# A change to a kernel

A Trainium2 kernel in Tile. Each change is traced through the code before it is run; then its result is given, and at the end why.

## The inputs

From the reference program:

~~~python
D_MODEL = 1024
BATCH = 1
SEQ = 512
DEPTH = 2
CHUNK = 64
MEM_LEN = 256
Q_BLOCK = 128
RMS_EPS = 1e-6
NEG_INF = -1e30
FOX_HEAD_DIM = 64
FOX_HEADS = (D_MODEL // 2) // FOX_HEAD_DIM
DIFF_QK_DIM = 64
DIFF_V_DIM = 2 * DIFF_QK_DIM
DIFF_HEADS = (D_MODEL // 2) // DIFF_V_DIM
ATTN_IN_WIDTH = 3 * FOX_HEADS * FOX_HEAD_DIM + FOX_HEADS + DIFF_HEADS * (4 * DIFF_QK_DIM + DIFF_V_DIM)
MLSTM_HEADS = 4
MLSTM_V_DIM = D_MODEL // MLSTM_HEADS
MLSTM_QK_DIM = MLSTM_V_DIM // 2
MLSTM_CONV = 4
MLSTM_IN_WIDTH = 2 * MLSTM_HEADS * MLSTM_QK_DIM + 2 * MLSTM_HEADS * MLSTM_V_DIM + 2 * MLSTM_HEADS
XATTN_HEADS = 4
XATTN_HEAD_DIM = D_MODEL // XATTN_HEADS
D_FF = 256 * math.ceil(8 * D_MODEL / 3 / 256)
FFN_CONV = 3
N_EVEN = (DEPTH + 1) // 2
N_ODD = DEPTH // 2
kernel_name = "fox_diff_mlstm_convffn_hybrid"
~~~

The reference program's inputs, by name, type and shape:

~~~text
x: float32 [1, 512, 1024]
mem: float32 [1, 256, 1024]
mix_norm: float32 [2, 1024]
xattn_norm: float32 [2, 1024]
mem_norm: float32 [2, 1024]
ffn_norm: float32 [2, 1024]
attn_w_in: float32 [1, 1024, 3080]
attn_fox_bf: float32 [1, 8]
diff_lq1: float32 [1, 64]
diff_lk1: float32 [1, 64]
diff_lq2: float32 [1, 64]
diff_lk2: float32 [1, 64]
diff_subln: float32 [1, 128]
attn_w_out: float32 [1, 1024, 1024]
mlstm_w_in: float32 [1, 1024, 3080]
mlstm_conv_qk: float32 [1, 4, 1024]
mlstm_b_i: float32 [1, 4]
mlstm_b_f: float32 [1, 4]
mlstm_head_norm: float32 [1, 1024]
mlstm_w_out: float32 [1, 1024, 1024]
xattn_wq: float32 [2, 1024, 1024]
xattn_wkv: float32 [2, 1024, 2048]
xattn_wo: float32 [2, 1024, 1024]
ffn_w_up: float32 [2, 1024, 5632]
ffn_conv_w: float32 [2, 3, 5632]
ffn_conv_b: float32 [2, 5632]
ffn_w_down: float32 [2, 2816, 1024]
final_norm: float32 [1024]
~~~

## The kernel

This version passes the check below. Parts that the changes do not touch are left out, as marked.

~~~python
import math
import numpy as np
import concourse.bass as bass
import concourse.tile as tile
from concourse import mybir
from concourse.masks import make_identity
F32 = mybir.dt.float32
F32R = mybir.dt.float32r
I32 = mybir.dt.int32
AF = mybir.ActivationFunctionType
ALU = mybir.AluOpType
AX = mybir.AxisListType
P = 128
SEQ = 512
# ... lines 15 to 17 left out
DFF = 2816
NPAIR = DFF // P
CHUNKS = [(0, 4), (4, 4), (8, 4), (12, 4), (16, 6)]
SEVEN = (4, 5, 6, 7, 8, 9, 10, 11, 12, 13, 14, 15, 16, 17, 18, 19, 20, 21)
# ... lines 22 to 28 stand in the diff
BIG = 1e30
OFF = 16
BANKS = {"s": ("s", 2), "b": ("s", 2), "w": ("w", 2), "t": ("w", 2)}
FOX_Q, FOX_K, FOX_V, FOX_F, DIF_Q, DIF_K, DIF_V = 0, 512, 1024, 1536, 1544, 2056, 2568
# ... lines 33 to 42 left out
class Item:
    def __init__(self, fn, dur, deps, prio, take, free, chain, pre, after, order, load, st):
        self.fn, self.dur, self.deps, self.prio, self.st = fn, dur, list(deps), prio, st
        self.take, self.free, self.chain, self.pre, self.after = take, free, chain, pre, after
        self.order, self.load = [o for o in order if o is not None], load
        self.ready = None
class Plan:
# ... lines 50 to 53 left out
        self.res = {k: [0.0] * n for k, n in res.items()}
        self.banks = {b: 0.0 for b in range(4) if b not in hold}
        self.res["acc"] = self.banks.values()
    def add(self, fn, dur=0.0, deps=(), prio=None, take=(), free=(), chain=(), pre=(), after=0.0, order=(), load=(), st=None):
        it = Item(fn, dur, [d for d in deps if d is not None], len(self.items) if prio is None else prio, take, free, chain, pre, after, order, load, st)
        it.n = len(self.items)
        self.items.append(it)
        return it
    def run(self):
        todo = sorted(self.items, key=lambda i: (i.prio, i.n))
        eng, t = self.eng, self.t
        while todo:
# ... lines 66 to 83 left out
            for r in pick.take:
                if r == "acc":
                    b = min(self.banks, key=self.banks.get)
                    del self.banks[b]
                    pick.st.setdefault("banks", []).append(b)
                else:
                    self.res[r].remove(min(self.res[r]))
# ... lines 91 to 101 left out
            pick.fn()
            for r in pick.free:
                if r == "acc":
                    self.banks[pick.st["banks"].pop(0)] = u
                else:
# ... lines 107 to 113 stand in the diff
        self.deps = [d for d in deps if d is not None]
        self.take, self.free = take, free
        self.end = None
        self.narrow, self.block = False, None
class Sched:
    def __init__(self, **res):
        self.tasks = []
        self.slots = {r: [0.0] * n for r, n in res.items()}
        self.turn = {r: 0 for r in res}
    def add(self, eng, dur, fn, deps, prio, take=(), free=(), lat=0.25):
        t = Task(eng, dur, fn, deps, prio, take, free, lat)
        t.n = len(self.tasks)
        self.tasks.append(t)
        return t
    def slot(self, r):
        s = self.slots[r]
        if r == "acc":
            return min(range(len(s)), key=lambda i: s[i])
        return self.turn[r] % len(s)
    def run(self):
        order = sorted(self.tasks, key=lambda t: (t.prio, t.n))
# ... lines 135 to 194 left out
class Builder:
# ... lines 196 to 199 left out
    def nm(self, s):
# ... lines 201 to 206 left out
    def til(self, pool, tag, shape=(P, 512), dtype=F32, bufs=None):
        return pool.tile(list(shape), dtype, tag=tag, name=self.nm(tag), bufs=bufs or 2)
# ... lines 209 to 212 left out
        tag, bufs = BANKS[tag]
        return self.til(self.aux, tag, bufs=bufs)
    def acc_bank(self, b):
        return self.til(self.acc, f"acc{b}", bufs=1)
    def parts(self, off=0):
# ... lines 218 to 220 left out
    def weight(self, src, cols=1024, off=0):
        raw, hi, lo = self.weight_tiles(off)
# ... lines 223 to 227 left out
    def split(self, hi, lo, v):
        self.nc.scalar.copy(hi, v)
        self.sub(lo, v, hi)
    def mm3(self, out, wh, wl, xh, xl, first, last, parts=False):
        mm = self.nc.tensor.matmul
        mm(out, wh, xh, start=first, stop=False, skip_group_check=parts)
        mm(out, wh, xl, start=False, stop=False, skip_group_check=parts)
        mm(out, wl, xh, start=False, stop=last, skip_group_check=parts)
    def proj(self, src, xh, xl, n=SEQ, nk=KB8):
        wh, wl = self.weight(src, nk * P)
        self.turn4 += 1
        ps = self.acc_bank(self.turn4 % 4)
# ... lines 240 to 243 left out
    def p_proj(self, pl, src, xs, evac, chain, deps=(), kdeps=None, edeps=(), prio=None, n=SEQ, nk=KB8, order=None, etake=(), per=2, eorder=(), load=(), off=0):
        order = order or list(range(nk))
        st = {}
        last = None
        cuts = list(range(0, nk, per)) + ([nk - 1] if per == 2 and nk > 6 else [])
        for c, e in zip(cuts, cuts[1:] + [nk]):
            ks = order[c:e]
            def fn(c=c, ks=ks):
                if c == 0:
                    st["w"] = self.weight(src, nk * P, off)
                    st["ps"] = self.acc_bank(st["banks"][0])
                (wh, wl), (xh, xl) = st["w"], xs()
                for j, k in enumerate(ks):
                    s = slice(k * P, (k + 1) * P)
                    self.mm3(st["ps"][:, :n], wh[:, s], wl[:, s], xh[k][:, :n], xl[k][:, :n], c + j == 0, c + j == nk - 1)
# ... lines 259 to 267 left out
    def p_proj_tok(self, pl, src, xs, ntok, evac, deps=(), kdeps=None, edeps=(), prio=None, n=512, etake=(), ready=None):
        st = {}
        last = None
        per = 1024 // n
        for k in range(KB8):
            def fn(k=k):
                c, k2 = divmod(k, per)
                if k2 == 0:
                    st["w"] = ready if ready and c == 0 else self.weight(src[c], off=0 if n == 512 else 48)
                if k == 0:
                    st["ps"] = [self.acc_bank(b) for b in st["banks"]]
                (wh, wl), (xh, xl) = st["w"], xs()
                mm = self.nc.tensor.matmul
                ws = slice(k2 * n, (k2 + 1) * n)
                for t in range(ntok):
                    ps = st["ps"][t][:, :n]
                    ts = slice(t * P, (t + 1) * P)
                    mm(ps, xh[k][:, ts], wh[:, ws], start=(k == 0), stop=False)
                    mm(ps, xh[k][:, ts], wl[:, ws], start=False, stop=False)
                    mm(ps, xl[k][:, ts], wh[:, ws], start=False, stop=(k == 7))
            first = k % per == 0
            last = pl.add(
                fn, 3 * ntok * MM * n / 512, [*deps, last, *(kdeps or {}).get(k, [])], prio,
                take=(("acc",) * ntok if k == 0 else ()) + (("wt",) if first else ()),
                free=("wt",) if k % per == per - 1 else (), pre=(("A", 0.95), ("D", 1.14)) if first else (), st=st,
            )
        return [
            pl.add(
                lambda t=t: evac(t, st["ps"][t][:, :n]), 0, [last, *edeps], prio, take=etake if t == 0 else (), free=("acc",),
                chain=(("A", 0.1 + 0.4 * n / 512), ("D", 0.07 + 0.6 * n / 512)), st=st,
            )
            for t in range(ntok)
        ]
    def p_norm(self, pl, state, n, done, scale, eps, fin, deps=(), prio=None, after=0.0, fdeps=(), chain=(("A", 0.5),)):
        st = {}
# ... lines 303 to 308 left out
    def x_norm(self, pl, prio=0, after=0.0, deps=()):
# ... lines 310 to 312 left out
    def xs(self):
        return self.xh, self.xl
    def p_out(self, pl, src, mixed, kdeps, gain, gi, order, prio, reload=False, order0=None):
# ... lines 316 to 326 left out
    def evac_tok(self, ps, r, hi, lo):
        nc = self.nc
        nc.scalar.activation(hi, ps, AF.Identity, scale=r)
        nc.vector.scalar_tensor_tensor(out=lo, in0=ps, scalar=r, in1=hi.bitcast(F32), op0=ALU.mult, op1=ALU.subtract)
    def rsqrt_cols(self, sq, n, scale, eps):
        nt = n // P
        ps = self.bank("b")
# ... lines 334 to 345 left out
        for _ in range(3):
# ... lines 347 to 352 left out
        ps = self.bank("b")
# ... lines 354 to 360 left out
        nc.scalar.activation(y, s, AF.Sqrt, scale=1.0 / DM, bias=self.eps[:])
# ... lines 362 to 374 left out
        ps = self.bank("b")
        for i, part in enumerate((rh, rl)):
# ... lines 377 to 401 left out
        ps = st["ps"] = self.bank("s")
        for t in range(4):
            self.nc.tensor.matmul(ps[:, 2 * t : 2 * t + 2], st["sq"][:, t * P : (t + 1) * P], self.ones2[:], start=True, stop=True)
    def squares(self, k, v, n, state):
        nc = self.nc
        if k == 0:
            state["sq"] = self.til(self.sp, "sq", bufs=1)
            nc.scalar.activation(state["sq"][:, :n], v, AF.Square)
        else:
            tmp = self.til(self.sp, "sqt", bufs=2)
            nc.scalar.activation(tmp[:, :n], v, AF.Square)
            nc.vector.tensor_tensor(out=state["sq"][:, :n], in0=state["sq"][:, :n], in1=tmp[:, :n], op=ALU.add)
    def gained(self, k, v, g, hi, lo):
        nc = self.nc
        nc.scalar.activation(hi, v, AF.Identity, scale=g)
# ... lines 417 to 428 left out
    def xadd(self, m, ps, reload=False):
# ... lines 430 to 432 left out
    def constants(self):
# ... lines 434 to 436 left out
        self.onesr = cp.tile([P, P], F32R, name="ones")
        self.ones = self.onesr[:].bitcast(F32)
# ... lines 439 to 448 left out
        ps = self.acc_bank(0)
        for _ in range(WARM):
# ... lines 451 to 455 left out
        raw = self.til(self.sp, "gw", (P, 8, m), bufs=1)
# ... lines 457 to 459 left out
        for a, hi, lo, n in [(p[0], p[1], p[2] - p[3], p[3]) for p in parts]:
# ... lines 461 to 464 left out
    def p_gate(self, pl, weights, w, evac, kdeps=None, edeps=(), prio=0):
        st = {}
        last = None
        for k in range(KB8):
            def fn(k=k):
                if k == 0:
                    st["g"] = weights()
                    st["ps"] = self.bank("w")
                mm = self.nc.tensor.matmul
                mm(st["ps"][:w, :], st["g"][:, k, :], self.xh[k][:], start=(k == 0), stop=False)
                mm(st["ps"][:w, :], st["g"][:, k, :], self.xl[k][:], start=False, stop=(k == 7))
            last = pl.add(fn, 2 * MM, [last, *(kdeps or {}).get(k, [])], prio, take=("w",) if k == 0 else ())
        return pl.add(lambda: evac(st["ps"]), 0, [last, *edeps], prio, free=("w",), chain=(("A", 0.5), ("D", 0.6), ("D", 0.6), ("D", 0.4)))
    def gate_rows(self, out, ps, hi, lo, n, bias):
        nc = self.nc
        t = self.til(self.sp, "sqt")[:n, :]
        nc.scalar.copy(t, ps[lo : lo + n, :])
        nc.vector.tensor_tensor(out=t, in0=ps[hi : hi + n, :], in1=t, op=ALU.add)
        nc.vector.tensor_tensor(out=t, in0=t, in1=self.rb[:n, :], op=ALU.mult)
        nc.vector.tensor_scalar(out=out, in0=t, scalar1=self.col(bias)[:n, :], scalar2=None, op0=ALU.add)
    def load_vec(self):
# ... lines 486 to 492 stand in the diff
        nc.vector.tensor_scalar(out=w, in0=e, scalar1=1.0, scalar2=None, op0=ALU.add)
        nc.scalar.activation(l, w, AF.Ln)
        nc.vector.tensor_scalar(out=w, in0=w, scalar1=-1.0, scalar2=None, op0=ALU.add)
# ... lines 496 to 499 left out
        nc.vector.tensor_tensor_scan(out=f, data0=self.ones[:h, 0:1].to_broadcast([h, SEQ]), data1=z, initial=0.0, op0=ALU.mult, op1=ALU.add)
        return f
    def split_rows(self, pool, *rows):
        t = pool.tile([P, SEQ], F32R, name=self.nm("rows"))
        self.nc.gpsimd.memset(t[:].bitcast(F32), 0.0)
        for n, v in enumerate(rows):
            h = v.shape[0]
            hi, lo = t[64 * n : 64 * n + h, :], t[64 * n + 32 : 64 * n + 32 + h, :]
            self.nc.scalar.copy(hi, v)
            part = self.til(self.sp, "sqt")
            self.nc.scalar.copy(part[:h, :], hi.bitcast(F32))
            self.nc.vector.tensor_tensor(out=lo, in0=v, in1=part[:h, :], op=ALU.subtract)
        return t
    def bcast_row(self, rows, c):
        ps = self.bank("b")
# ... lines 515 to 519 left out
        nc, mp = self.nc, self.mp
# ... lines 521 to 530 left out
    def k_parts(self, ps, par):
        nc, mp = self.nc, self.mp
        tk = self.til(mp, "tmp")
# ... lines 534 to 544 left out
    def p_qk(self, pl, dq, dk, par, kdeps, edeps, prio):
        st = {}
        q = self.p_proj(
            pl, dq, self.xs, lambda ps: st.update(q=self.q_parts(ps)), (("D", 0.66), ("A", 0.52), ("D", 0.6), ("D", 0.6)), load=(("A", 0.52),),
            kdeps=kdeps, edeps=edeps, prio=prio, etake=("qk",),
        )
        k = self.p_proj(
            pl, dk, self.xs, lambda ps: st.update(k=self.k_parts(ps, par)), (("D", 0.6), ("A", 0.52), ("D", 0.6), ("D", 0.6)), load=(("A", 1.56),),
            kdeps=kdeps, edeps=edeps, prio=prio, eorder=[q],
        )
        return st, [q, k]
    def p_soft(self, pl, st, s, i, bias, deps, prio):
        nc, mp = self.nc, self.mp
        n = P * (i + 1)
        nn = max(n, 256)
        res = {}
        def score():
            qa, (ka, kb) = st["q"][s], st["k"][s]
            ps = self.bank("s")
            b = bias()
            qs = qa[:, i * P : (i + 1) * P]
            nc.tensor.matmul(ps[:, :nn], qs, ka[:, :nn], start=True, stop=False)
            nc.tensor.matmul(ps[:, :nn], qs, kb[:, :nn], start=False, stop=True)
            e = res["e"] = self.x[self.turns % 8]
            self.turns += 1
            sm = res["sm"] = self.til(self.sp, "sm", (P, 4), bufs=12)
            nc.vector.tensor_tensor_reduce(
                out=e[:, :n], in0=ps[:, :n], in1=b, scale=1.0, scalar=3.0e38, op0=ALU.add, op1=ALU.min, accum_out=sm[:, 0:1]
            )
        def expo():
            e, sm = res["e"], res["sm"]
            nc.scalar.activation(e[:, :n], e[:, :n], AF.Exp, scale=-1.0, bias=sm[:, 0:1], accum_out=sm[:, 1:2])
            nc.vector.reciprocal(out=sm[:, 2:3], in_=sm[:, 1:2])
        a = pl.add(score, 2 * MM * nn / 512, deps, prio, take=("s", "e"), free=("s",), chain=(("D", 0.07 + 0.54 * n / 512),))
        b = pl.add(expo, 0, [a], prio, chain=(("A", 0.3 + 0.4 * n / 512), ("D", 0.08)))
        return res, a, b
    def p_turn(self, pl, res, i, pt, deps, prio):
        n = (i + 1) / 4
        return pl.add(
            lambda: self.turn(res["e"], i, pt["t"]), 0.43 * n, deps, prio, take=("w",), free=("w", "e"), chain=(("A", 0.1 + 0.4 * n),) if i % 2 else (("D", 0.07 + 0.54 * n),)
        )
    def turn(self, e, i, pt):
        nc = self.nc
        ps = self.bank("t")
        for j in range(i + 1):
            nc.tensor.transpose(ps[:, j * P : (j + 1) * P], e[:, j * P : (j + 1) * P], self.ident[:])
        n = min(i + 1, 3)
        copy = nc.scalar.copy if i % 2 else nc.vector.tensor_copy
        copy(pt[:].rearrange("p (a b) -> p a b", b=512)[:, :n, i * P : (i + 1) * P], ps[:, : n * P].rearrange("p (a b) -> p a b", b=P))
        if i == 3:
            nc.vector.tensor_copy(pt[:, 1024:1152], ps[:, 384:512])
    def weigh(self, v, cols, pt):
        ps = self.bank("w")
        for j in range(4):
            at = 1024 if j == 3 else 640 * j
            self.nc.tensor.matmul(ps[:, j * P : 512], v[j][:, cols], pt[:, at : at + 512 - j * P], start=(j == 0), stop=(j == 3))
        return ps
    def p_values(self, pl, src, n, edeps, prio, kdeps=None, ready=None):
        out = [None] * 4
        def evac(t, ps):
            out[t] = self.til(self.mp, "v", bufs=8)
            self.nc.scalar.activation(out[t][:, :n], ps, AF.Identity, scale=self.r[:, t : t + 1])
        return out, self.p_proj_tok(pl, src, self.xs, 4, evac, edeps=edeps, prio=prio, kdeps=kdeps, n=n, etake=("v",), ready=ready)
    def lam(self):
# ... lines 609 to 621 left out
        nc.vector.scalar_tensor_tensor(out=le[:], in0=ln[:], scalar=1.0, in1=ly[:], op0=ALU.add, op1=ALU.mult)
        self.nlam = self.til(self.sp, "nlam", (P, 1), bufs=1)
        nc.vector.tensor_scalar(out=self.nlam[:], in0=le[:, 1:2], scalar1=le[:, 0:1], scalar2=-0.2, op0=ALU.subtract, op1=ALU.add)
    def mix0(self):
        nc, t, tc = self.nc, self.t, self.tc
        with tc.tile_pool(name="mix0", bufs=1, reuse_waits="tile") as mp:
# ... lines 628 to 633 left out
            sub8 = self.warm[:, 2:3]
            dmask = mp.tile([P, 512], F32, name="dmask")
            nc.vector.memset(dmask[:], 0.0)
            nc.vector.memset(dmask[0:64, 448:512], BIG)
            mh, ml = ([None if k in (2, 3) else mp.tile([P, SEQ], F32R, name=f"{n}{k}") for k in range(8)] for n in ("mh", "ml"))
            pl = Plan(s=2, w=2, e=8, qk=2, pt=3, ta=NTA, v=2, wt=3)
            self.state = {}
            self.turns = 0
            self.xh, self.xl = [None] * 8, [None] * 8
            self.x = [self.xp.tile([P, SEQ], F32, name=f"x{k}") for k in range(KB8)]
            gw = self.gate_weights(t["gate0"], 8, [(0, 0, 40, 8)])
            vw = self.weight_tiles()
            halves = [slice(0, 512), slice(512, 1024)]
            for k in range(KB8):
                nc.sync.dma_start(self.x[k][:], t["x"][k])
# ... lines 649 to 652 left out
            xk, sq, last, vd, sums = {}, {}, None, [], []
            for k in range(KB8):
                def gained(k=k):
                    self.xh[k] = self.til(self.xp, f"xh{k}", dtype=F32R, bufs=1)
                    self.xl[k] = self.til(self.xp, f"xl{k}", dtype=F32R, bufs=1)
# ... lines 658 to 661 left out
                xk[k] = [pl.add(gained, 0, (), 0, chain=(("A", 0.61), ("D", 0.66)), after=at)]
                c = (("A", 0.52), ("D", 0.6)) if k else (("A", 0.52),)
                last = pl.add(lambda k=k: self.first_squares(k, sq), 0, (), 0, chain=c, after=at, order=[last])
                sums.append(last)
                if k < 2:
                    def part(k=k):
# ... lines 668 to 678 left out
            norm = pl.add(inverse, 0, [last], 0.5, free=("s",), chain=(("A", 0.3), ("D", 1.2)))
            norm = pl.add(spread, 0.5, [norm], 0.5, take=("s",), free=("s",), chain=(("A", 0.5),))
# ... lines 681 to 686 left out
            def decays():
                f = self.log_sigmoid_sum(rows["z"], 8, mp, "ta", "tb", "tmp", NTA)
                rows["f"] = self.split_rows(mp, f)
            g = self.p_gate(pl, lambda: gw, 40, gates, xk, [norm], 1)
            g = pl.add(decays, 0, [g], 1, take=("ta", "ta"), free=("ta", "ta"), chain=(("A", 1.0), ("D", 4.0), ("A", 1.0), ("D", 0.6)), after=DECAY_AT)
            kd = {}
            used = []
            for h in range(4):
                p = 10 + 10 * h
                if h == 0:
                    v, ve = self.p_values(pl, t["dv"], 512, [norm], p - 1, xk, vw[1:])
                    used = []
                st, qk = self.p_qk(pl, t["dq"][h], t["dk"][h], h % 2, xk, [norm], p)
                pt = {}
                got = pl.add(lambda pt=pt: pt.update(t=self.til(mp, "pt", (P, 1536), bufs=3)), 0, qk, p + SOFT_PRIO, take=("pt",))
                ss, ts = [], []
                for i in range(4):
                    n = P * (i + 1)
                    bias = lambda n=n: dmask[:, 512 - n : 512]
                    r1, a1, b1 = self.p_soft(pl, st, 0, i, bias, qk, p + SOFT_PRIO)
                    r2, a2, b2 = self.p_soft(pl, st, 1, i, bias, qk, p + SOFT_PRIO)
                    def both(r1=r1, r2=r2, n=n):
                        e1, s1, e2, s2 = r1["e"], r1["sm"], r2["e"], r2["sm"]
                        nc.vector.tensor_tensor(out=s2[:, 3:4], in0=s2[:, 2:3], in1=self.nlam[:], op=ALU.mult)
                        nc.scalar.activation(e2[:, :n], e2[:, :n], AF.Copy, scale=s2[:, 3:4])
                        nc.vector.scalar_tensor_tensor(out=e1[:, :n], in0=e1[:, :n], scalar=s1[:, 2:3], in1=e2[:, :n], op0=ALU.mult, op1=ALU.add)
                    c = pl.add(both, 0, [b1, b2], p + SOFT_PRIO, free=("e",), chain=(("D", 0.08), ("A", 0.1 + 0.45 * n / 512), ("D", 0.07 + 0.6 * n / 512)))
                    ss += [a1, a2]
                    ts.append(self.p_turn(pl, r1, i, pt, [c, got], p + SOFT_PRIO))
                pl.add(lambda: None, 0, ss, p + SOFT_PRIO, free=("qk",))
                sq, o = {}, {}
                def weigh(h=h, pt=pt, sq=sq, o=o, v=v):
                    ps = self.weigh(v, slice(h * P, h * P + P), pt["t"])
                    o["o"] = self.til(mp, "ta", bufs=NTA)
                    sq["sq"] = self.til(mp, "tb")
                    nc.scalar.copy(o["o"][:], ps[:])
                    nc.scalar.activation(sq["sq"][:], o["o"][:], AF.Square)
                w = pl.add(weigh, 2.14, ts + ve, p + SOFT_PRIO, take=("w", "ta"), free=("w", "pt"), chain=(("A", 0.5),))
                used.append(w)
                if h == 3:
                    pl.add(lambda: None, 0, used, p + SOFT_PRIO, free=("v",))
                w = pl.add(lambda: None, 0, [w], p + SOFT_PRIO, chain=(("A", 0.52),))
                def scaled(r, rb, h=h, o=o):
                    q = o["o"]
                    nc.vector.scalar_tensor_tensor(out=q[:], in0=q[:], scalar=sub8, in1=rb[:], op0=ALU.mult, op1=ALU.mult)
                    self.split(mh[4 + h][:], ml[4 + h][:], q[:])
                f = self.p_norm(pl, sq, SEQ, (), 1.0 / P, EPS, scaled, [w], p + SOFT_PRIO, chain=(("D", 0.66),))
                kd[4 + h] = [pl.add(lambda: None, 0, [f], p + SOFT_PRIO, free=("ta",), chain=(("A", 0.52), ("D", 0.6)))]
            for p_ in range(4):
                p = 50 + 10 * p_
                if p_ % 2 == 0:
                    v, ve = self.p_values(pl, t["fv"][p_ // 2], 256, [norm], p - 1, xk)
                    used = []
                st, qk = self.p_qk(pl, t["fq"][p_], t["fk"][p_], p_ % 2, xk, [norm], p)
                ss = []
                kd[p_] = []
                items = []
                for s in range(2):
                    h = 2 * p_ + s
                    pt = {}
# ... lines 747 to 752 left out
                    got = pl.add(lambda pt=pt: pt.update(t=self.til(mp, "pt", (P, 1536), bufs=3)), 0, qk, p + SOFT_PRIO, take=("pt",))
                    items.append((h, s, pt, fb, b, got, []))
                for i in range(4):
                    n = P * (i + 1)
                    for h, s, pt, fb, b, got, ts in items:
# ... lines 758 to 763 left out
                        r1, a1, b1 = self.p_soft(pl, st, s, i, bias, qk + [b], p + SOFT_PRIO)
# ... lines 765 to 796 left out
    def p_memory(self, pl, layer, at, step, order=()):
        nc, mp = self.nc, self.memp
# ... lines 799 to 809 left out
        for k in range(KB8):
            def prep(k=k):
                both = self.til(mp, "mem", (P, 2, MEM), F32R, bufs=8)
                self.mem.append((both[:, 0, :], both[:, 1, :]))
                hi, lo = self.mem[k]
# ... lines 815 to 825 left out
    def p_fill(self, pl, layer, after, prio, blocks):
        self.fills = []
        for b in range(blocks):
            st = {}
            last = None
            for m in (2 * b, 2 * b + 1):
                for k in range(0, KB8, 4):
                    def fn(m=m, k=k, st=st):
                        if k == 0:
                            st["w"] = self.weight(self.t["xk"][layer, m], off=OFF)
                            if m % 2 == 0:
                                st["ps"] = self.acc_bank(st["banks"][0])
                        (wh, wl), (xh, xl) = st["w"], self.mems()
                        ps = st["ps"][:, m % 2 * MEM : m % 2 * MEM + MEM]
                        for j in range(k, k + 4):
                            s = slice(j * P, (j + 1) * P)
                            self.mm3(ps, wh[:, s], wl[:, s], xh[j], xl[j], j == 0, j == 7)
# ... lines 843 to 849 left out
    def xattn(self, layer):
        nc, t, tc = self.nc, self.t, self.tc
        with tc.tile_pool(name=f"xa{layer}", bufs=1, reuse_waits="tile") as mp:
# ... lines 853 to 860 left out
            norm = self.x_norm(pl, 0, deps=self.xdone[7])
# ... lines 862 to 864 left out
            for h in range(4):
                p = 10 + 10 * h
                ke = []
                for m in (2 * h, 2 * h + 1):
# ... lines 869 to 873 left out
                    if m < 2 * len(self.fills):
                        st = self.fills[m // 2]
                        ke.append(
                            pl.add(
                                lambda keys=keys, st=st, m=m: keys(st["ps"], at=m % 2 * MEM), 0, (), p, free=("acc",) if m % 2 else (), chain=kc, st=st,
                                order=ke[-1:] if m % 2 else (),
# ... lines 880 to 888 left out
                qe = []
# ... lines 890 to 901 left out
                if h % 2 == 0:
                    cs = slice(256 * h, 256 * h + 512)
                    def values(tk, ps, cs=cs):
                        self.evac_tok(ps, self.memr[:, tk : tk + 1], vh[:, tk, cs], vl[:, tk, cs])
# ... lines 906 to 928 left out
                    def turn(res=res, sl=sl, pts=pts):
                        tp = self.bank("t")
                        for j in range(2):
                            nc.tensor.transpose(tp[:, j * P : (j + 1) * P], res["e"][:, j * P : (j + 1) * P], self.ident[:])
                        self.split(pts["h"][:, :, sl], pts["l"][:, :, sl], tp[:, :MEM].rearrange("p (a b) -> p a b", b=P))
# ... lines 934 to 957 left out
    def ffn_steps(self, layer, mp):
        nc, t = self.nc, self.t
        sc = Sched(raw=3, h=3, s2=1, s4=1, a22=1, sa=3, sb=2, ra=1, hs=2, c=1, dr=2, v=1, u2=1, u3=1, act=10, acc=4, s=2, w=2)
        add = sc.add
# ... lines 962 to 969 left out
        def pe(dur, fn, deps, take=(), free=()):
# ... lines 971 to 980 left out
            def fn():
                to = raw_tile(st, tag)[:, :cols]
                nc.sync.dma_start(to.rearrange("p (a b) -> p a b", a=2) if len(src.shape) == 3 else to, src)
            return add("SP", 0.0017 * cols, fn, (), at, [(tag, st)], (), 4.0)
        def parts(st, off=0):
            st["wh"], st["wl"] = self.parts(off)
        def weight(src, cols, at, tag="raw", off=0):
# ... lines 988 to 1003 left out
        def block(src, nk, xs, at, bank, deps, steps, tag="raw", off=0):
# ... lines 1005 to 1008 left out
                def fn(c=c):
                    if c == 0:
                        st["ps"] = self.acc_bank(st["_acc"]) if bank == "acc" else self.bank(bank)
                    for k in range(c * per, (c + 1) * per):
                        self.mm3(st["ps"][:], *st["rows"](k), *xs(k), k == 0, k == nk - 1)
# ... lines 1014 to 1020 left out
            def sums():
                n["ps"] = self.bank("s")
                for i in range(4):
                    nc.tensor.matmul(n["ps"][:, 2 * i : 2 * i + 2], prev["sq"][:, i * P : (i + 1) * P], self.ones2[:], start=True, stop=True)
# ... lines 1025 to 1033 left out
        th, tl = ([mp.tile([P, 1024], F32R, name=f"t{i}{layer}{k}", tag=f"t{i}{k}") for k in range(4)] for i in "hl")
# ... lines 1035 to 1063 left out
        def tail(p, st, deps, at):
# ... lines 1065 to 1087 left out
            def hi():
# ... lines 1089 to 1093 left out
        def rows(st, at):
            def fn():
                st["hs_"] = hs2[st["_hs"]]
            return add("-", 0.0, fn, (), at, [("hs", st)])
        def plain(p, fill):
            st = {}
            at = clock[0]
            get = rows(st, at + 5.0)
            ready = []
            for j in range(2):
                b, last = block(t["up"][layer, 22 * j + p], KB8, own, clock[0], "acc", (), 2)
                last.block, b["step"] = b, (16, 32)[layer]
                def evac(j=j, b=b):
# ... lines 1107 to 1113 left out
        def seven(p, fill):
            st, sa, sb, r2, f1, f3, s2, s4, a22 = ({} for _ in range(9))
# ... lines 1116 to 1122 left out
            b1 = load(sa, "sa", up2[p][:, :, :512], 1024, at - 20.0)
            b1 = onto(lambda: sa["sa"][:], lambda: A2, 1024, [b1], at - 16.0)
# ... lines 1125 to 1128 left out
            def split(s, cols, deps, due, alloc, take, raw, free=()):
                def hi():
                    alloc()
                    nc.scalar.copy(s["wh"][:, :cols], raw())
                h = add("ACT", act(cols), hi, deps, due - 3.0, take)
                return add("DVE", tt(cols), lambda: self.sub(s["wl"][:, :cols], raw(), s["wh"][:, :cols]), [h], due - 2.0, (), free)
            def s2_():
                tt_(out=raw_tile(sb, "sb")[:], in0=sa["sa"][:, 512:], in1=r2["raw"][:, :512], op=ALU.add)
            b2 = add("DVE", tt(512), s2_, [b1, l2], at - 5.0, [("sb", sb)])
# ... lines 1138 to 1163 left out
            get = rows(st, at + 2.0)
# ... lines 1165 to 1235 left out
        if layer == 1:
            self.finish(mp, *(list(p) for p in zip(*(acts[p] for p in range(16, 22)))))
            return
        self.state = state
    def mix1(self):
        nc, t, tc = self.nc, self.t, self.tc
# ... lines 1242 to 1263 stand in the diff
                    nc.tensor.transpose(ups[:, s * 4 : s * 4 + 4], gt["u"][:, s * P : (s + 1) * P], self.ident[:H, :H])
# ... lines 1265 to 1279 stand in the diff
                nc.vector.tensor_tensor(out=hs[:, 3:515], in0=ps[:], in1=self.rb[:], op=ALU.mult)
                c = self.til(mp, "cv")
                w = [self.col("mcw", tap * 8 + blk) for tap in range(4)]
                nc.scalar.activation(c[:], hs[:, 3:515], AF.Identity, scale=w[3])
                for tap in (2, 1, 0):
                    nc.vector.scalar_tensor_tensor(out=c[:], in0=hs[:, tap : tap + 512], scalar=w[tap], in1=c[:], op0=ALU.mult, op1=ALU.add)
                th = self.til(mp, "th")
                nc.scalar.activation(th[:], c[:], AF.Tanh, scale=0.5)
                nc.vector.scalar_tensor_tensor(out=c[:], in0=th[:], scalar=1.0, in1=c[:], op0=ALU.add, op1=ALU.mult)
                out = self.til(mp, tag, bufs=2)
                nc.scalar.activation(out[:], c[:], AF.Copy, scale=scale)
                return out
            mh, ml = [None] * 8, [None] * 8
            kd = {}
            cc = (("D", 0.6), ("A", 0.52), ("D", 1.98), ("A", 0.52), ("D", 0.66), ("A", 0.52))
# ... lines 1295 to 1300 stand in the diff
                ke = self.p_proj(pl, t["mqk"][4 + h], self.xs, lambda ps, h=h, st=st: st.update(k=conv(ps, 4 + h, 0.5, "k")), cc, edeps=[norm], prio=p, eorder=[qe])
                oe = []
                for d in range(2):
                    def gate(ps, d=d, st=st):
                        s_ = st["og"][d] = self.til(mp, "sg", bufs=4)
                        nc.vector.tensor_tensor(out=s_[:], in0=ps[:], in1=self.rb[:], op=ALU.mult)
                        nc.scalar.activation(s_[:], s_[:], AF.Tanh, scale=0.5)
                        nc.vector.tensor_scalar(out=s_[:], in0=s_[:], scalar1=1.0, scalar2=0.5, op0=ALU.add, op1=ALU.mult)
                    oe.append(self.p_proj(pl, t["mog"][2 * h + d], self.xs, gate, (("D", 0.6), ("A", 0.52), ("D", 0.34)), edeps=[norm], prio=p + OGATE_PRIO))
                def most(h=h, st=st):
                    mxp = self.bcast_row(gt["rows"], h)
                    st["mx"] = self.til(mp, "mxb", bufs=1)
                    nc.scalar.copy(st["mx"][:], mxp[:])
                def emts(h=h, st=st):
                    mtp = self.bcast_row(gt["rows"], 8 + h)
                    st["emt"] = self.til(mp, "emt", bufs=1)
                    nc.scalar.activation(st["emt"][:], mtp[:], AF.Exp, scale=-1.0)
                b1 = pl.add(most, MM, [uc, qe], p, take=("s",), free=("s",), chain=(("A", 0.5),))
                b2 = pl.add(emts, MM, [uc, qe], p + 1, take=("s",), free=("s",), chain=(("A", 0.5),))
                got = pl.add(lambda: None, 0, [qe, ke], p + 1, take=("at",))
                ss, xs_ = [], []
                for s in range(4):
                    lo = s * P
                    n = 512 - lo
                    def score(s=s, h=h, lo=lo, n=n, st=st):
                        mk = self.til(mp, "mk")
                        nc.gpsimd.affine_select(
                            out=mk[:, :n], in_=st["mx"][:, lo:512], pattern=[[1, n]], compare_op=ALU.is_ge, fill=BIG, base=lo - s * P, channel_multiplier=-1
                        )
                        nc.scalar.activation(mk[:, :n], mk[:, :n], AF.Exp, scale=-1.0, bias=gt["c"][:, 4 * s + h : 4 * s + h + 1])
# ... lines 1331 to 1361 stand in the diff
                        c0 = (256 * h + P * d) % 512
# ... lines 1363 to 1378 stand in the diff
                        nc.vector.scalar_tensor_tensor(out=nm[:], in0=nm[:], scalar=self.col("hn", 2 * h + d), in1=rb[:], op0=ALU.mult, op1=ALU.mult)
                    for d in range(2):
                        b = 2 * h + d
                        nm = st["num"][d]
                        nc.vector.tensor_tensor(out=nm[:], in0=nm[:], in1=st["og"][d][:], op=ALU.mult)
                        if h == 3:
                            mh[b], ml[b] = (self.til(mp, "v", dtype=F32R, bufs=8) for _ in range(2))
                        elif b == 5:
                            mh[b], ml[b] = (self.til(mp, tag, dtype=F32R) for tag in "qk")
                        else:
                            mh[b], ml[b] = (self.til(mp, "mixed", dtype=F32R, bufs=10) for _ in range(2))
                        self.split(mh[b][:], ml[b][:], nm[:])
                f = self.p_norm(pl, st, SEQ, (), 1.0 / 256, 0.0, scaled, ns, p + 3, fdeps=oe, chain=(("D", 1.32),))
                for d in range(2):
                    f = pl.add(lambda: None, 0, [f], p + 3, chain=(("D", 0.6), ("A", 0.52), ("D", 0.6)))
# ... lines 1394 to 1399 left out
    def finish(self, mp, ah, al):
# ... lines 1401 to 1406 left out
        def add(m, ps, c):
            x = self.x[m][:, c]
            nc.vector.tensor_tensor(out=x, in0=ps[:, c], in1=x, op=ALU.add)
            if m == 0:
                nc.scalar.activation(sq[:, c], x, AF.Square)
            else:
                end = m == 7 and c == HALF[1]
                tmp = outs[0] if end else self.til(self.sp, "sqt")
                nc.scalar.activation(tmp[:, c], x, AF.Square)
                nc.vector.tensor_tensor(out=sq[:, c], in0=sq[:, c], in1=tmp[:, c], op=ALU.add)
            nc.scalar.activation(x, x, AF.Identity, scale=self.col("fin", m))
# ... lines 1418 to 1435 left out
        ps = [self.acc_bank(b) for b in range(3)]
        own = [lambda b=b: self.acc_bank(b) for b in range(4)]
        banks = [[own[3], lambda: self.bank("w"), lambda: self.bank("w"), lambda: self.bank("s")], own]
        def part(m, c):
# ... lines 1440 to 1444 left out
        def norm(c):
# ... lines 1446 to 1466 left out
            tc.tile_pool(name="wp", bufs=1) as self.wp,
            tc.tile_pool(name="acc", bufs=1, space=M) as self.acc,
            tc.tile_pool(name="aux", bufs=1, space=M) as self.aux,
# ... lines 1470 to 1487 left out
def layout(i):
# ... lines 1489 to 1515 left out
    parts = {
# ... lines 1517 to 1549 left out
~~~

## The check

Each version is built for the chip and then run in the instruction-level simulator with its race detector on. The run must end, and the outputs must be finite and agree with the reference within bounds. A version can fail by a data race, a semaphore race, a deadlock, NaN or inf, wrong values, a read of memory that it has not written, or a refusal by the build. The simulator fills memory that was never written with NaN and refuses most reads of bytes that still belong to an earlier tile. Tile gives a tile its slot at its first write; tiles of one tag take their slots in the order in which the code first writes them, while other ready work may be reordered; a deadlock over slots is found when the kernel is built.

## Change 1, to the kernel above

~~~diff
--- before.py
+++ after.py
@@ -22,7 +22,7 @@
 EPS = 1e-6
 X_AT, X_STEP = 2.6, 0.6
 WARM = 12
-DECAY_AT = 90.0
+DECAY_AT = 95.0
 MEM_AT, MEM_STEP = (140.0, 90.0), (24.0, 16.0)
 FILLS, FILL_AT, FILL_PRIO = 2, (210.0, 140.0), 99
 SOFT_PRIO, OGATE_PRIO, V1_PRIO = 5, 18, 31
@@ -107,7 +107,7 @@
                     self.res[r].append(u)
         self.t = t
         return t
-MM = 0.216
+MM = 0.2275
 class Task:
     def __init__(self, eng, dur, fn, deps, prio, take, free, lat):
         self.eng, self.dur, self.fn, self.prio, self.lat = eng, dur, fn, prio, lat
@@ -486,7 +486,7 @@
         self.nc.sync.dma_start(self.vec[:, 8:], self.t["vec"][:, 8:])
     def log_sigmoid_sum(self, z, h, pool, ta, tb, tc, na=2):
         nc = self.nc
-        g = lambda tag: self.til(pool, tag, (P, SEQ), bufs={"num": 4, ta: na}.get(tag, 2))[:h, :]
+        g = lambda tag: self.til(pool, tag, (P, SEQ), bufs=na if tag == ta else 2)[:h, :]
         e, w, l = g(ta), g(ta), g(tb)
         nc.scalar.activation(e, z, AF.Abs)
         nc.scalar.activation(e, e, AF.Exp, scale=-1.0)
@@ -1242,22 +1242,23 @@
         H = 4
         with tc.tile_pool(name="mix1", bufs=1, reuse_waits="tile") as mp:
             self.mp = mp
-            pl = Plan(s=2, w=2, at=2, q=2, wt=3)
+            pl = Plan(s=2, w=2, at=1, q=2, wt=3)
             norm = self.x_norm(pl, 0, after=5.0)
             gt = {}
             def gates(ps):
-                zi = self.til(mp, "cv")[:H, :]
-                zf = self.til(mp, "th")[:H, :]
+                zi = gt["u"] = self.til(mp, "cv")[:H, :]
+                zf = gt["f"] = self.til(mp, "th")[:H, :]
                 self.gate_rows(zi, ps, 0, 64, H, "bi")
                 self.gate_rows(zf, ps, 32, 96, H, "bf")
+            def decays():
+                zi, zf = gt["u"], gt["f"]
                 f = self.log_sigmoid_sum(zf, H, mp, "mk", "num", "th")
                 nc.vector.tensor_tensor(out=zi, in0=zi, in1=f, op=ALU.subtract)
                 mx = self.til(mp, "mk")[:H, :]
                 nc.vector.tensor_tensor_scan(out=mx, data0=zi, data1=zi, initial=0.0, op0=ALU.max, op1=ALU.max)
-                mt = self.til(mp, "num", bufs=4)[:H, :]
+                mt = self.til(mp, "num")[:H, :]
                 nc.vector.tensor_tensor(out=mt, in0=f, in1=mx, op=ALU.add)
                 gt["rows"] = self.split_rows(mp, mx, mt)
-                gt["u"] = zi
             def ucols():
                 ups = self.bank("b")
                 for s in range(4):
@@ -1265,15 +1266,28 @@
                 gt["c"] = self.til(self.sp, "ucol", (P, 16), bufs=1)
                 nc.vector.tensor_copy(gt["c"][:], ups[:, :16])
             g = self.p_gate(pl, lambda: self.gate_weights(t["gate1"], 8, [(0, 0, 68, 4), (4, 32, 100, 4)]), 100, gates, edeps=[norm], prio=1)
-            g = pl.add(lambda: None, 0, [g], 1, chain=(("A", 1.0), ("D", 7.0)))
-            uc = pl.add(ucols, 0.4, [g], 2, take=("s",), free=("s",), chain=(("D", 0.1),))
             v = [[None] * 4, [None] * 4]
             ves = []
-            for nh in range(2):
-                def values(tk, ps, nh=nh):
-                    v[nh][tk] = self.til(mp, "v", bufs=8)
-                    nc.scalar.activation(v[nh][tk][:], ps, AF.Identity, scale=self.r[:, tk : tk + 1])
-                ves.append(self.p_proj_tok(pl, t["mv"][nh], self.xs, 4, values, edeps=[norm], prio=2 if nh == 0 else V1_PRIO))
+            def values(tk, ps):
+                r = self.r[:, tk : tk + 1]
+                hi, lo = (self.til(mp, "v", dtype=F32R, bufs=8) for _ in range(2))
+                self.evac_tok(ps, r, hi[:], lo[:])
+                whole = None
+                if tk == 3:
+                    whole = self.til(mp, "v3", bufs=1)
+                    nc.scalar.activation(whole[:], ps, AF.Identity, scale=r)
+                v[0][tk] = hi, lo, whole
+            def wholes(tk, ps):
+                v[1][tk] = self.til(mp, "v1", bufs=4)
+                nc.scalar.activation(v[1][tk][:], ps, AF.Identity, scale=self.r[:, tk : tk + 1])
+            def halved(tk):
+                hi, lo = (self.til(mp, "v", dtype=F32R, bufs=8) for _ in range(2))
+                self.split(hi[:], lo[:], v[1][tk][:])
+                v[1][tk] = hi, lo, v[1][tk]
+            for nh, evac in enumerate((values, wholes)):
+                ves.append(self.p_proj_tok(pl, t["mv"][nh], self.xs, 4, evac, edeps=[norm], prio=(2, V1_PRIO)[nh]))
+            g = pl.add(decays, 0, [g], 2, chain=(("A", 1.0), ("D", 4.0), ("A", 1.0), ("D", 1.2)), order=ves[0])
+            uc = pl.add(ucols, 0.4, [g], 2, take=("s",), free=("s",), chain=(("D", 0.1),))
             def conv(ps, blk, scale, tag):
                 hs = self.til(mp, "hs", (P, 576), bufs=1)
                 nc.gpsimd.memset(hs[:, 0:3], 0.0)
@@ -1295,6 +1309,9 @@
             for h in range(H):
                 p = 10 + 10 * h
                 st = {"og": {}, "at": {}, "num": {}}
+                if h == 2:
+                    ves[1] = [pl.add(lambda tk=tk: halved(tk), 0, [ves[1][tk], *used], p, chain=(("A", 0.52), ("D", 0.6))) for tk in range(4)]
+                used = []
                 qe = self.p_proj(
                     pl, t["mqk"][h], self.xs, lambda ps, h=h, st=st: st.update(q=conv(ps, h, 0.5 * 128.0**-0.5, "q")), cc, edeps=[norm], prio=p, etake=("q",)
                 )
@@ -1331,31 +1348,43 @@
                         ps = self.bank("s")
                         ks = slice(s * P, (s + 1) * P)
                         nc.tensor.matmul(ps[:, :n], st["k"][:, ks], st["q"][:, lo:512], start=True, stop=True)
-                        a = self.til(mp, f"at{s}", (P, n), bufs=2)
-                        nc.vector.tensor_tensor(out=a[:], in0=ps[:, :n], in1=mk[:, :n], op=ALU.mult)
-                        st["at"][s] = (a, lo, n)
-                    a = pl.add(score, 4 * MM * n / 512, [qe, ke, b1, got], p + 1, take=("s",), free=("s",), chain=(("D", 0.07 + 0.54 * n / 512),))
+                        a = mk
+                        if s == 0:
+                            a = st["sum"] = self.til(mp, "asum", bufs=1)
+                        elif s == 3:
+                            a = self.til(mp, "at3", (P, n))
+                        nc.vector.tensor_tensor(out=a[:, :n], in0=ps[:, :n], in1=mk[:, :n], op=ALU.mult)
+                        if s == 3:
+                            st["at"][s] = a
+                        else:
+                            st["at"][s] = [self.til(mp, f"at{s}{i}", (P, n), F32R, bufs=1) for i in "hl"]
+                            self.split(st["at"][s][0][:], st["at"][s][1][:], a[:, :n])
+                        if s:
+                            total = st["sum"][:, lo:]
+                            nc.vector.tensor_tensor(out=total, in0=total, in1=a[:, :n], op=ALU.add)
+                    w = n / 512
+                    a = pl.add(score, 1.68e-3 * n, [qe, ke, b1, got], p + 1, take=("s",), free=("s",), chain=(("D", 0.07 + 0.54 * w),))
                     ss.append(a)
+                    if s < 3:
+                        a = pl.add(lambda: None, 0, [a], p + 1, chain=(("A", 0.1 + 0.42 * w), ("D", 0.06 + 0.54 * w)))
+                    if s:
+                        se = pl.add(lambda: None, 0, [a], p + 1, chain=(("D", 0.06 + 0.54 * w),))
                     xs_.append(a)
                 pl.add(lambda: None, 0, ss, p + 1, free=("q",))
-                def sums(st=st):
-                    asum = st["sum"] = self.til(mp, "mk")
-                    at = st["at"]
-                    nc.vector.tensor_tensor(out=asum[:, P:], in0=at[0][0][:, P:], in1=at[1][0][:], op=ALU.add)
-                    for s in (2, 3):
-                        nc.vector.tensor_tensor(out=asum[:, s * P :], in0=asum[:, s * P :], in1=at[s][0][:], op=ALU.add)
-                se = pl.add(sums, 0, xs_, p + 1, chain=(("D", 1.3),))
+                def sumparts(st=st):
+                    st["parts"] = [self.til(mp, f"asum{i}", dtype=F32R, bufs=1) for i in "hl"]
+                    self.split(st["parts"][0][:], st["parts"][1][:], st["sum"][:])
+                se = pl.add(sumparts, 0, [se], p + 1, chain=(("A", 0.52), ("D", 0.6)))
                 def dens(st=st):
                     den = self.bank("w")
-                    asum = st["sum"]
-                    nc.tensor.matmul(den[:, :P], self.ones[:], st["at"][0][0][:, :P], start=True, stop=True)
-                    nc.tensor.matmul(den[:, P:], self.ones[:], asum[:, P:], start=True, stop=True)
+                    for i, part in enumerate(st["parts"]):
+                        nc.tensor.matmul(den[:], self.onesr[:], part[:], start=i == 0, stop=i == 1)
                     emt = st["emt"]
                     sq = st["sq"] = self.til(mp, "hsq", bufs=1)
                     nc.scalar.activation(sq[:], den[:], AF.Abs)
                     nc.vector.scalar_tensor_tensor(out=emt[:], in0=emt[:], scalar=1e15, in1=sq[:], op0=ALU.min, op1=ALU.max)
                     nc.scalar.activation(sq[:], emt[:], AF.Square, scale=math.sqrt(EPS * 2.0))
-                de = pl.add(dens, 0.86, [se, b2], p + 1, take=("w",), free=("w",), chain=(("A", 0.5),))
+                de = pl.add(dens, 0.46, [se, b2], p + 1, take=("w",), free=("w",), chain=(("A", 0.5),))
                 ns = []
                 for d in range(2):
                     def nums(h=h, d=d, st=st):
@@ -1363,16 +1392,18 @@
                         c = slice(c0, c0 + P)
                         vv = v[h // 2]
                         ps = self.bank("w")
-                        for s in range(4):
-                            a, lo, n = st["at"][s]
-                            nc.tensor.matmul(ps[:, lo:], vv[s][:, c], a[:], start=(s == 0), stop=(s == 3))
-                        nm = st["num"][d] = self.til(mp, "num", bufs=4)
+                        for s in range(3):
+                            self.mm3(ps[:, s * P :], vv[s][0][:, c], vv[s][1][:, c], st["at"][s][0][:], st["at"][s][1][:], s == 0, False)
+                        nc.tensor.matmul(ps[:, 3 * P :], vv[3][2][:, c], st["at"][3][:], start=False, stop=True)
+                        nm = st["num"][d] = self.til(mp, "num")
                         nc.scalar.copy(nm[:], ps[:])
+                    def squares(d=d, st=st):
                         th = self.til(mp, "th")
-                        nc.scalar.activation(th[:], nm[:], AF.Square)
+                        nc.scalar.activation(th[:], st["num"][d][:], AF.Square)
                         nc.vector.tensor_tensor(out=st["sq"][:], in0=st["sq"][:], in1=th[:], op=ALU.add)
-                    a = pl.add(nums, 2.14, xs_ + ves[h // 2] + [de], p + 1, take=("w",), free=("w",) + (("at",) if d else ()), chain=(("A", 0.5),))
-                    ns.append(pl.add(lambda: None, 0, [a], p + 1, chain=(("A", 0.52), ("D", 0.6))))
+                    a = pl.add(nums, 1.77, xs_ + ves[h // 2], p + 1, take=("w",), free=("w",) + (("at",) if d else ()), chain=(("A", 0.5),))
+                    used.append(a)
+                    ns.append(pl.add(squares, 0, [a, de], p + 1, chain=(("A", 0.52), ("D", 0.6))))
                 def scaled(r, rb, h=h, st=st):
                     for d in range(2):
                         nm = st["num"][d]
~~~

### Trace

1. Hunks in order.
 - `DECAY_AT` and `MM` alter only planner times.
 - `log_sigmoid_sum`: tag `num` drops from 4 slots to 2.
 - `mix1`: `at=2` becomes `at=1`; `gates` is cut into `gates` and `decays`; `mt` uses `num` with 2 slots.
 - Values: `v` becomes 8 F32R halves, plus new `v3` (1 slot) and `v1` (4 slots); `halved` refills `v` at h=2.
 - `score`: in place on `mk`, with new `asum`, `at0h`..`at2l` at one slot each, and `at3`.
 - `sumparts` adds `asumh` and `asuml`; `dens` uses `onesr`; `nums` uses `mm3`; `squares` is separated; `num` has 2 slots.

2. Names in the gate path. `gates` sets `gt["u"]` and `gt["f"]`; `decays` has `[g]` as dependency, so it runs later and reads both. `ucols` depends on `decays`. It transposes `gt["u"]`, the same `zi` tile that `tensor_tensor(out=zi, in0=zi, in1=f...)` rewrote. The removed `gt["u"] = zi` is therefore replaced.

3. Could holding `zi` (`cv`) and `zf` (`th`) starve `conv`, or the reverse? `decays` has prio 2 and `order=ves[0]`; the first `conv` has prio 10 and follows a further 24-matmul projection. In code order `decays` writes its tiles first. If one `conv` came earlier, it would take the second slot of each tag and release it without any help from `decays`.

4. Is `num` with 2 slots enough inside `decays`? `l` is one tile and `mt` another. Where `f` lives is in left-out lines. If `f` is also `num`, then `l` is dead once `f` exists and `mt` takes its slot. For `mk`, `e` and `w` are dead before `mx`.

5. Values, nh=0: tk 0..3 each write two `v` tiles, 8 in all, and tk=3 also writes `v3`. `evac_tok` takes `hi[:]` and calls `hi.bitcast(F32)`, as its xattn caller does. Both halves come from ACT and DVE writes into F32R tiles. nh=1: four `v1` tiles.

6. Refill of `v`. At h=2, `used` still holds the h=1 items, because `used = []` comes after the `if`. The comprehension evaluates `*used` at once. The h=0 numerators precede those of h=1, since `at=1` is released only by d=1 of the previous head. `halved` tiles 9..16 wait for releases of tiles 1..8, whose readers are the `nums` of h=0 and 1, already emitted. At h=3 the `mh`, `ml` tiles (17..20) need halves read by `nums` of h=3, which `scaled` follows. No cycle forms.

7. `score`, by s: s=0 gives n=512 and `a` = `asum`; s=1 gives n=384, `a` = `mk`; s=2 gives n=256; s=3 gives n=128, `a` = `at3`. Shapes of the halves are (P, n), and `total = st["sum"][:, lo:]` has width n. The in-place `mk` multiply has one PSUM input and one SBUF input at equal indices, which the Trainium skill allows (at most one PSUM tensor input for VectorE). `asum` is split before s=1 adds into it, and Tile tracks the read followed by the write.

8. Can `sumparts` run before all the adds? The last `se` depends on the s=3 score alone. All four scores share prio and dependencies and are taken in number order, so s=3 is emitted last. The real order of data then comes from Tile's dependency on `asum`.

9. `dens`: two matmuls, `onesr` by `asumh` then `asuml`, start on the first and stop on the second, over 512 columns. The column sum equals the former one; hi+lo keeps precision. Stationary and moving operands are both F32R.

10. `nums`: the first `mm3` has start=True on columns 0..511, so the whole bank's bits are cleared and then set. Later matmuls on columns 128.., 256.. and 384.. add without start. That suits the skill's PSUM rule on `first_mm`. The last is F32 by F32, `vv[3][2]` by `at3` of 128 columns: `v3` for h<2, and `v1` for h≥2 through `hi, lo, v[1][tk]`. Dropping lo·lo is negligible. The accumulator is fp32, so following F32R products with an F32 one is sound arithmetic.

11. Slots of `at*h`, `at*l`: one each. h+1 writes after `nums` d=1 of h, which frees `at`. `asum`: its h+1 write waits for `sumparts` of h, which needs no later head.

12. `num` with 2 slots across heads: does h=1's copy block? `scaled` of h=0 waits for `oe`, at prio 28, while h=1's `nums` have prio 21, so the copies may be written in code before `scaled` of h=0. They then wait for `scaled`, holding both `w` banks. What `scaled` of h=0 needs: norm banks (`s`/`b`), `acc` banks, `sg` (4 slots, h=0's gates first), `mixed`. Apart from this head's own `nums`, `dens` and `squares`, none uses `w`, `th` or `num`, and Tile may place this other ready work ahead. A cycle would need `dens` of h=0 (bank `w`) after both `nums` of h=1. `dens` of h=0, prio 11, follows its sums by about 1 us, while h=1 must first take `at`, score and split. That ordering is very unlikely.

13. `squares` has `[a, de]`, so `st["sq"]` and `st["num"][d]` both exist, and `hsq` is written by `dens` first. Removing `de` from `nums` leaves no reader of `sq` early. `p_norm` takes `ns`, which are the squares.

14. Space: growth is `v3` 2 KiB, `v1` 8, `asum` trio 6; `at` goes from 10 to 9+1, `num` shrinks by 4. Net +12 KiB per partition. The total cannot be formed from the printed lines.

15. Weighing: no printed line gives a race, an unwritten read or a wrong sum. The riskiest new access is the `num` copy of head h+1 into a slot held until `scaled` of head h; it is closed by `scaled` depending, apart from its own head's `nums`, `dens` and `squares`, only on norms and `oe`, which use other tags. Residual risks are the unformed space total and the slot order under new planner times. The forecast is that the version will pass.

Verdict before the run: it passes the check (chance of passing: 75 in 100).

### Result

The version deadlocked.

~~~text
DeadlockException: Deadlock detected!
Tile mk_1757_9130 (needed by I-9131, InstTensorScalarAffineSelect from kernel.py::1344) is waiting for a slot of tag 'mk' of pool 'mix1' (bufs=2); all of that tag's slots are held by mk_1745_9074, mk_1753_9117.
Tile mxb_1699_8892 (needed by I-8893, InstTensorCopy from kernel.py::1330) is waiting for a slot of tag 'mxb' of pool 'mix1' (bufs=1); all of that tag's slots are held by mxb_1679_8801.
Tile emt_1702_8898 (needed by I-8899, InstActivation from kernel.py::1334) is waiting for a slot of tag 'emt' of pool 'mix1' (bufs=1); all of that tag's slots are held by emt_1682_8807.
Tile s_1722_8993 (needed by I-8994, InstMatmult from kernel.py::335) is waiting for a slot of tag 's' of pool 'aux' (bufs=2); all of that tag's slots are held by s_1697_8888, s_1700_8894.
Tile v_1794_9277 (needed by I-9279, InstTensorCopy from kernel.py::229) is waiting for a slot of tag 'v' of pool 'mix1' (bufs=8); all of that tag's slots are held by v_1589_8424, v_1590_8425, v_1591_8428, v_1592_8429, v_1593_8432, v_1594_8433, v_1792_9273, v_1793_9274.
Tile sg_1884_9644 (needed by I-9645, InstTensorTensor from kernel.py::1323) is waiting for a slot of tag 'sg' of pool 'mix1' (bufs=4); all of that tag's slots are held by sg_1667_8745, sg_1672_8780, sg_1817_9351, sg_1833_9422.
Tile acc0_1930_9842 (needed by I-9843, InstMatmult from kernel.py::233) is waiting for a slot of tag 'acc0' of pool 'acc' (bufs=1); all of that tag's slots are held by acc0_1881_9613.
Tile wh_1948_9969 (needed by I-9972, InstTensorCopy from kernel.py::229) is waiting for a slot of tag 'wh' of pool 'wp' (bufs=3); all of that tag's slots are held by wh_1928_9837, wh_1935_9878, wh_1938_9908.
Tile acc1_1940_9913 (needed by I-9914, InstMatmult from kernel.py::233) is waiting for a slot of tag 'acc1' of pool 'acc' (bufs=1); all of that tag's slots are held by acc1_1888_9654.
[cut]
~~~

## Trying a fix

The cut message holds a cycle over `s`. Banks `s_1697` and `s_1700` belong to `most` and `emts` of a later head; their copies wait for `mxb_1699` and `emt_1702`, while `mxb_1679` and `emt_1682` are held. The names fit heads 2 and 1. `mxb_1679` still has the `affine_select` into `mk_1757` to serve, which waits for `mk_1745` and `mk_1753`; those wait for score products in `s`, behind the two banks. The norm's `s_1722` waits too. `at=1` set this off: head 1's scores wait in the plan for `got`, while `b1` and `b2` of head 2 need only `[uc, qe]` and overtake them. A repair can keep a head's broadcasts behind the earlier head's scores. Making both wait for `got` does so without giving back the second `at` slot.

~~~diff
--- before.py
+++ after.py
@@ -1333,7 +1333,7 @@
                     st["emt"] = self.til(mp, "emt", bufs=1)
                     nc.scalar.activation(st["emt"][:], mtp[:], AF.Exp, scale=-1.0)
-                b1 = pl.add(most, MM, [uc, qe], p, take=("s",), free=("s",), chain=(("A", 0.5),))
-                b2 = pl.add(emts, MM, [uc, qe], p + 1, take=("s",), free=("s",), chain=(("A", 0.5),))
                 got = pl.add(lambda: None, 0, [qe, ke], p + 1, take=("at",))
+                b1 = pl.add(most, MM, [uc, got], p, take=("s",), free=("s",), chain=(("A", 0.5),))
+                b2 = pl.add(emts, MM, [uc, got], p + 1, take=("s",), free=("s",), chain=(("A", 0.5),))
                 ss, xs_ = [], []
                 for s in range(4):
~~~

`at` is freed by the second `nums` of a head, which follows all four of its scores, so the next `mxb` copy waits only for selects whose banks come earlier. `emt` still waits for `dens`, which `nums` no longer names; that head's `dens` needs `w` and `hsq`, and so the previous norm, whose banks should come earlier by the plan. Shifted orders, two `num` slots and the unformed space total remain the risks. Passing is more likely than not. Chance of passing: 70 in 100.

The patched version produced NaN or inf.

~~~text
NonfiniteError: dt.float32@ta_233_1248_set:[[512, 128], [1, 512]]_acted has 8192 nonfinite elements, 12.5%
~~~

### A second try, on top of the first

The first fault is gone: no deadlock is reported, and one that it hid shows. The message names `ta_233`, likely a `mix0` output `o["o"]` at its `Square`. 8192 elements are 128 partitions by 64 columns, the 64 queries to which `dmask` gives `BIG`; 1e30 squared overflows. So a raw score, not an exponential, reached `turn`. `score` takes `self.x[self.turns % 8]` in rotation, but the plan only counts eight `e`. `both` frees the count of `e2` before `p_turn` frees that of `e1`; a ninth score may then be emitted in between and overwrite the older `e1`. The new `MM` and `DECAY_AT` shift the plan's order and likely set this off. A repair can tie each count to its tile: a list of spare indices does, without restoring the old times.

~~~diff
--- before.py
+++ after.py
@@ -566,5 +566,6 @@
             nc.tensor.matmul(ps[:, :nn], qs, ka[:, :nn], start=True, stop=False)
             nc.tensor.matmul(ps[:, :nn], qs, kb[:, :nn], start=False, stop=True)
-            e = res["e"] = self.x[self.turns % 8]
+            res["x"] = self.spare.pop(0)
+            e = res["e"] = self.x[res["x"]]
             self.turns += 1
             sm = res["sm"] = self.til(self.sp, "sm", (P, 4), bufs=12)
@@ -581,6 +582,9 @@
     def p_turn(self, pl, res, i, pt, deps, prio):
         n = (i + 1) / 4
+        def fn():
+            self.turn(res["e"], i, pt["t"])
+            self.spare.append(res["x"])
         return pl.add(
-            lambda: self.turn(res["e"], i, pt["t"]), 0.43 * n, deps, prio, take=("w",), free=("w", "e"), chain=(("A", 0.1 + 0.4 * n),) if i % 2 else (("D", 0.07 + 0.54 * n),)
+            fn, 0.43 * n, deps, prio, take=("w",), free=("w", "e"), chain=(("A", 0.1 + 0.4 * n),) if i % 2 else (("D", 0.07 + 0.54 * n),)
         )
     def turn(self, e, i, pt):
@@ -640,4 +644,5 @@
             self.state = {}
             self.turns = 0
+            self.spare = list(range(KB8))
             self.xh, self.xl = [None] * 8, [None] * 8
             self.x = [self.xp.tile([P, SEQ], F32, name=f"x{k}") for k in range(KB8)]
@@ -711,4 +716,5 @@
                         nc.scalar.activation(e2[:, :n], e2[:, :n], AF.Copy, scale=s2[:, 3:4])
                         nc.vector.scalar_tensor_tensor(out=e1[:, :n], in0=e1[:, :n], scalar=s1[:, 2:3], in1=e2[:, :n], op0=ALU.mult, op1=ALU.add)
+                        self.spare.append(r2["x"])
                     c = pl.add(both, 0, [b1, b2], p + SOFT_PRIO, free=("e",), chain=(("D", 0.08), ("A", 0.1 + 0.45 * n / 512), ("D", 0.07 + 0.6 * n / 512)))
                     ss += [a1, a2]
~~~

Each score now takes an index only after its last reader was emitted, and Tile orders the overwrite behind that reader, so no raw score can reach `turn`. The list and the count of eight agree if left-out lines free `e` only through `p_turn`; otherwise `pop` finds an empty list. The eight first indices keep their old order. A further fault in `mix1`, whose values the stopped run never reached, could still show. A pass is somewhat more likely than not. Chance of passing: 74 in 100.

The patched version passed the check.

The pass confirms both patches together. In the message between them, the deadlock was gone and non-finite values had appeared. Both cure faults rather than quiet the check, though the patched version was not run on a chip. The trigger, `MM` or `DECAY_AT`, was not isolated, and that `p_turn` alone frees the other `e` counts was a guess at left-out lines. Waiting for `got` also keeps a head's broadcasts behind the earlier head's second `nums` in the plan. `emts` still lacks a dependency on the earlier `dens`.

## Why change 1 failed

Tile gives slots of one tag in the order of first writes, so steps that together fill every bank of a tag must not all be emitted before work that frees their single-slot destinations and itself needs such a bank. Here `most` and `emts` of one head filled both. With `at=2` the earlier head's scores could go sooner; nothing else in the printed plan guarded `mxb`.

The second rule concerns `e`: a plan count says how many buffers are spare, not which. Rotation is right only if the buffer whose turn comes has itself been freed; frees in the order of takes ensure that. Here `both` always frees `e2` before `p_turn` frees the older `e1`, so before the change only the planner's times kept a new score off a live buffer.

On a chip. The build stops while the instructions are being ordered, so no program exists and nothing reaches a chip.

The trace in hindsight. No step visited `most` or `emts`. Step 1 noted "`at=2` becomes `at=1`", and step 6 used its release by `d=1`, yet no step asked what the next head may emit while scores wait for `got`. Printed lines showed it: `b1` depends on `[uc, qe]`, and `mxb` has one slot.

Step 12 came nearest. It listed "norm banks (`s`/`b`)" among the needs of `scaled` and took them as obtainable; its "very unlikely" cycle through `num` and `w` was a different one. Step 15 repeated the error, closing the risk because norms "use other tags". Steps 6 and 11 checked the readers of `v` and the tags of `sumparts`, not whether the scores before them could run. Step 6 also gave all eight `v` tiles `nums` as readers, but `nums` reads `vv[3][2]` only, so the halves of `tk=3` have none; this did not cause the failure.

Step 1 also passed over `MM` and `DECAY_AT` because they "alter only planner times". Those times decide the order of emission, on which `self.x[self.turns % 8]` relied, so code that the diff left alone needed a look too.

Step 14's net +12 KiB recounts correctly, and the patched version showed that the total fits.

To carry over. When a change lowers a planner token count that gates one head's work, list each bank-filling step of the next head that does not take that token, and check that together they cannot hold every bank while their single-slot destinations wait for the gated work. When planner times change, check also every buffer picked by rotation: the buffer whose turn comes must already be free, which frees in the order of takes ensure, or else each count must carry its buffer.
